# A change to a kernel

A Trainium2 kernel in Tile. Each change is traced through the code before it is run; then its result is given, and at the end why.

## The inputs

From the reference program:

~~~python
D_MODEL = 1024
BATCH = 1
SEQ = 2048
DEPTH = 1
GRID_W = 64
CTX_LEN = 256
D_MIX = D_MODEL
EPS = 1e-6
A_GROUPS = 4
A_WIDTH = D_MIX // 2
A_GROUP_DIM = A_WIDTH // A_GROUPS
CHUNK_A = 128
ROWS_PER_CHUNK = CHUNK_A // GRID_W
B_HEADS = 4
B_WIDTH = D_MIX - A_WIDTH
B_DV = B_WIDTH // B_HEADS
B_DK = B_DV // 2
B_KEY_WIDTH = B_HEADS * B_DK
GATE_RANK = 16
GATE_TAU = 16.0
CHUNK_B = 64
N_GROUPS = 8
EXPERTS_PER_GROUP = 8
N_EXPERTS = N_GROUPS * EXPERTS_PER_GROUP
TOP_K = 2
D_EXPERT = D_MODEL // 2
MOE_BLOCK = 128
OFF_AU = 0
OFF_AV = OFF_AU + A_WIDTH
OFF_BQ = OFF_AV + A_WIDTH
OFF_BR = OFF_BQ + B_KEY_WIDTH
OFF_BK = OFF_BR + B_WIDTH
OFF_BV = OFF_BK + B_KEY_WIDTH
OFF_BG = OFF_BV + B_WIDTH
D_IN = OFF_BG + 2 * GATE_RANK
kernel_name = 'hymba_gmlp_gla_hmoe_dit'
_drawn_inputs = setup_inputs
def setup_inputs(seed: int = 0) -> dict:
    key = jax.random.key(seed)
    ks = jax.random.split(key, 32)
    L, D = DEPTH, D_MODEL
    nrm = lambda k, shape, s: jax.random.normal(k, shape, jnp.float32) * s
    return {
        'x': nrm(ks[0], (BATCH, SEQ, D), 1.0),
        'c': nrm(ks[1], (BATCH, D), 1.0),
        'ctx': nrm(ks[2], (BATCH, CTX_LEN, D), 1.0),
        'c_ctx': nrm(ks[3], (D,), 1.0),
        'w_mod': nrm(ks[4], (L, D, 6 * D), 0.5 * D ** -0.5),
        'b_mod': nrm(ks[5], (L, 6 * D), 0.01),
        'g_norm1': 1.0 + nrm(ks[6], (L, D), 0.01),
        'w_in': nrm(ks[7], (L, D, D_IN), D ** -0.5),
        'ln_v_g': 1.0 + nrm(ks[8], (L, A_WIDTH), 0.01),
        'ln_v_b': nrm(ks[9], (L, A_WIDTH), 0.01),
        'w_sp': nrm(ks[10], (L, A_GROUPS, CHUNK_A, CHUNK_A), CHUNK_A ** -0.5),
        'b_sp': 1.0 + nrm(ks[11], (L, A_GROUPS, CHUNK_A), 0.01),
        'w_gate_up': nrm(ks[12], (L, 2, GATE_RANK, B_KEY_WIDTH), GATE_RANK ** -0.5),
        'b_gate': nrm(ks[13], (L, 2, B_KEY_WIDTH), 0.01),
        'g_gla': 1.0 + nrm(ks[14], (L, B_WIDTH), 0.01),
        'w_out': nrm(ks[15], (L, D_MIX, D), D_MIX ** -0.5),
        'g_norm2': 1.0 + nrm(ks[16], (L, D), 0.01),
        'w_router_g': nrm(ks[17], (L, D, N_GROUPS), D ** -0.5),
        'b_router_g': nrm(ks[18], (L, N_GROUPS), 0.01),
        'w_router_e': nrm(ks[19], (L, D, N_EXPERTS), D ** -0.5),
        'b_router_e': nrm(ks[20], (L, N_EXPERTS), 0.01),
        'w1': nrm(ks[21], (L, N_EXPERTS, D, D_EXPERT), D ** -0.5),
        'w3': nrm(ks[22], (L, N_EXPERTS, D, D_EXPERT), D ** -0.5),
        'w2': nrm(ks[23], (L, N_EXPERTS, D_EXPERT, D), D_EXPERT ** -0.5),
        'g_final': 1.0 + nrm(ks[24], (D,), 0.01),
    }
def setup_inputs(seed=0):
    import zlib
    import numpy as np
    out = dict(_drawn_inputs(seed))
    spreads = {}
    factors = {'ctx': 6.405,
     'c_ctx': 8.0,
     'b_mod': 4.192,
     'g_norm1': 8.0,
     'ln_v_g': 8.0,
     'ln_v_b': 8.0,
     'b_sp': 8.0,
     'b_gate': 8.0,
     'g_gla': 8.0,
     'g_norm2': 8.0,
     'b_router_g': 8.0,
     'b_router_e': 25.258,
     'g_final': 31.505}
    for name, (base, spread) in spreads.items():
        noise = np.random.default_rng([zlib.crc32(name.encode()), seed]).standard_normal(out[name].shape)
        drawn = base * np.exp(spread * noise) if base else spread * noise
        out[name] = __import__('jax').numpy.asarray(drawn.astype(out[name].dtype))
    for name, factor in factors.items():
        out[name] = (out[name] * factor).astype(out[name].dtype)
    return out
~~~

## The kernel

This version passes the check below. Parts that the changes do not touch are left out, as marked.

~~~python
from contextlib import ExitStack
import concourse.bass as bass
import concourse.tile as tile
from concourse import mybir
from concourse._compat import with_exitstack
F32 = mybir.dt.float32
F32R = mybir.dt.float32r
BF = mybir.dt.bfloat16
I32 = mybir.dt.int32
U32 = mybir.dt.uint32
AF = mybir.ActivationFunctionType
OP = mybir.AluOpType
AX = mybir.AxisListType
P = 128
S, D, LC = 2048, 1024, 256
KD = D // P
NT, NCT = S // P, LC // P
NP, NCP = NT // 2, NCT // 2
H, DK, DV, CB = 4, 64, 128, 64
G, NE, EG, F = 8, 64, 8, 512
KF = F // P
EPS = 1e-6
RS_C = 2.0 ** -65.56
@with_exitstack
def kernel_body(ctx: ExitStack, tc: tile.TileContext, a: dict, out: bass.AP):
# ... lines 26 to 28 left out
    const = ctx.enter_context(tc.tile_pool(name="const", bufs=1))
    dram = ctx.enter_context(tc.tile_pool(name="dram", bufs=1, space=bass.MemoryType.DRAM))
    ps1 = ExitStack()
    psp = ps1.enter_context(tc.tile_pool(name="ps", bufs=1, space=bass.MemoryType.PSUM))
    wa = ctx.enter_context(tc.tile_pool(name="wa", bufs=14))
    wb = ctx.enter_context(tc.tile_pool(name="wb", bufs=16))
    p1s = ExitStack()
    p1k = p1s.enter_context(tc.tile_pool(name="p1k", bufs=1))
    p1x = p1s.enter_context(tc.tile_pool(name="p1x", bufs=4))
    NB = {"tp": 2, "mm": 4, "aux": 2}
    def pt(tag, shape, name):
        return psp.tile(list(shape), F32, name=name, tag=tag, bufs=NB[tag])
    def dt(name, shape):
        return dram.tile(list(shape), F32, name=name)
# ... lines 43 to 51 left out
    def rsqrt(sm, dst, src, scale, n):
        x = sm.tile([P, n], F32, name="rs_x", tag=f"rs_x{n}", bufs=2)
        t = sm.tile([P, n], F32, name="rs_t", tag=f"rs_t{n}", bufs=2)
        vec.tensor_scalar(x, src, scale, EPS, op0=OP.mult, op1=OP.add)
        vec.tensor_scalar(t.bitcast(I32), x.bitcast(I32), 1, 0x7FFFFFFF,
                          op0=OP.logical_shift_right, op1=OP.bitwise_xor)
        vec.tensor_scalar(dst, t, RS_C, None, op0=OP.mult)
        for _ in range(3):
            vec.scalar_tensor_tensor(t, dst, -0.5, dst, op0=OP.mult, op1=OP.mult)
            vec.tensor_tensor(t, t, x, op=OP.mult)
            vec.scalar_tensor_tensor(dst, t, 1.5, dst, op0=OP.add, op1=OP.mult)
    def split_w(raw, hi, lo):
        act.activation(hi, raw, AF.Copy)
        vec.tensor_tensor(lo, raw, hi.bitcast(F32), op=OP.subtract)
    def mm3(o, lh, ll, wh, wl, start, stop):
        pe.matmul(o, lh, wh, start=start, stop=False)
        pe.matmul(o, lh, wl, start=False, stop=False)
        pe.matmul(o, ll, wh, start=False, stop=stop)
    def wraw(stg, src, n, per, cols, tag="x", bufs=2):
        out_ = []
        for k0 in range(0, n, per):
            m = min(per, n - k0)
            raw = stg.tile([P, m, cols], F32, name="raw", tag=tag, bufs=bufs)
            sp.dma_start(out=raw, in_=src[:, k0:k0 + m])
            out_.append(raw)
        return out_
    def wsplit1(raw, wp, hs, ls):
        m, cols = raw.shape[1], raw.shape[2]
        hi = wp.tile([P, m, cols], F32R, name="hi", tag="w")
        lo = wp.tile([P, m, cols], F32R, name="lo", tag="w")
        split_w(raw, hi, lo)
        hs += [hi[:, i] for i in range(m)]
        ls += [lo[:, i] for i in range(m)]
    def cload(name, shape, src=None, dt=F32, p=const):
        t = p.tile(list(shape), dt, name=name)
        sp.dma_start(out=t, in_=a[name] if src is None else src)
        return t
    es = ExitStack()
    wk = es.enter_context(tc.tile_pool(name="p1a", bufs=1))
    XT = {}
    def xload(pr):
        isc = pr < 0
        XT[pr] = []
        for t in range(2):
            x = wk.tile([P, D], F32, name="x", tag="x", bufs=2)
            r0 = (2 * (pr + NCP if isc else pr) + t) * P
            sp.dma_start(out=x, in_=(a["ctx"] if isc else a["x"])[r0:r0 + P])
            XT[pr].append(x)
    cs = cload("cs", [P, KD, 2])
# ... lines 101 to 103 left out
    sig = const.tile([P, KD, 2], F32, name="sig")
    act.activation(sig, cs, AF.Silu)
    aT = const.tile([P, KD, 2], F32, name="aT")
    shT = const.tile([P, KD, 2], F32, name="shT")
    mrow = wa.tile([2, 2, 512], F32, name="mrow0", tag="w"), wa.tile([2, 2, 512], F32, name="mrow1", tag="w")
    bmod = wa.tile([2, D], F32, name="bmod0", tag="w"), wa.tile([2, D], F32, name="bmod1", tag="w")
    for half in range(2):
        sp.dma_start(out=bmod[half], in_=a["b_mod"][:, half * D:(half + 1) * D].to_broadcast([2, D]))
    g1T = cload("g1T", [P, KD], p=p1k)
    mtile = [wb.tile([P, D], F32, name="wt", tag="w") for _ in range(2 * KD)]
# ... lines 114 to 118 left out
    wup = p1k.tile([33, H, 2, DK], F32, name="wup")
# ... lines 120 to 125 left out
    dec = p1k.tile([P, 2 * (NT + NCT), H], F32, name="dec")
# ... lines 127 to 129 left out
    zgT = [wk.tile([33, P], F32, name=f"zgT{i}") for i in range(2)]
    for z in zgT:
        vec.memset(z[32:33], 1.0)
    sf = [wk.tile([64, 512], F32, name=f"sf{i}") for i in range(2)]
    vec.memset(sf[0], 0.0)
    tt = wk.tile([P, 4, P], F32, name="tt")
    wsp = wk.tile([P, 4, P], F32, name="wsp")
    lng = wk.tile([P, 4], F32, name="lng")
    nsf = 0
    def xnorm(pr):
        ss = wk.tile([P, 2], F32, name="ss", tag="ss")
        for t in range(2):
            sq = wk.tile([P, D], BF, name="sq", tag="ke")
            act.activation(sq, XT[pr][t], AF.Square, accum_out=ss[:, t:t + 1])
        rs = wk.tile([P, 2], F32, name="rs", tag="rs")
        rsqrt(wk, rs, ss, 1.0 / D, 2)
        for t in range(2):
            vec.tensor_scalar(XT[pr][t], XT[pr][t], rs[:, t:t + 1], None, op0=OP.mult)
    XH, XL = {}, {}
    def xhl_new(pr, g):
        for X, n in ((XH, "xh"), (XL, "xl")):
            if g == 0:
                X[pr] = []
            X[pr].append(p1x.tile([P, 2, 256], F32R, name=n, tag=n))
        return XH[pr][-1], XL[pr][-1]
    def xtr(pr, g):
        isc = pr < 0
# ... lines 157 to 162 left out
        xf = wk.tile([P, 2, 256], F32, name="xf", tag="xf", bufs=2)
        j = 1 if isc else 0
        for i in range(2):
            c = 2 * g + i
# ... lines 167 to 169 left out
        if not isc:
            pool.dma_start(out=xD[pr, :, 2 * g:2 * g + 2], in_=xf)
    KG, PV, KZ, VV, LA, PB, PR, KDt, KE = ({} for _ in range(9))
    def lhs(pr, t, k):
        ts = slice(t * P, (t + 1) * P)
        return XH[pr][k // 2][:, k % 2, ts], XL[pr][k // 2][:, k % 2, ts]
    def kv_mm(pr, t, k0, k1):
        ti = 2 * pr + t
        if k0 == 0:
            KG[ti] = pt("mm", [P, 288], "kg")
            PV[ti] = pt("mm", [P, 512], "pv")
        for k in range(k0, k1):
            lh, ll = lhs(pr, t, k)
            mm3(KG[ti], lh, ll, kgh[k], kgl[k], k == 0, k == KD - 1)
            mm3(PV[ti], lh, ll, vh[k], vl[k], k == 0, k == KD - 1)
        if k1 == KD:
            KZ[ti] = wk.tile([P, 288], F32, name="kz", tag="kz", bufs=2)
            act.activation(KZ[ti], KG[ti], AF.Copy)
            VV[ti] = wk.tile([P, 512], F32, name="vv", tag="vv", bufs=2)
# ... lines 189 to 191 left out
    def zg_t(ti):
        pz = pt("tp", [32, P], "pz")
        pe.transpose(pz, KZ[ti][:, 256:288], ident)
        vec.tensor_copy(zgT[ti % 2][0:32], pz)
    def lg_mm(ti):
        lg = pt("aux", [P, 512], "lg")
        pe.matmul(lg, zgT[ti % 2], wup_f, start=True, stop=True)
        LA[ti] = wk.tile([P, 512], F32, name="la", tag="la")
        e1 = wk.tile([P, 512], F32, name="e1", tag="e1")
        act.activation(e1, lg, AF.Abs)
        act.activation(e1, e1, AF.Exp, scale=-1.0)
        act.activation(e1, e1, AF.Ln, bias=1.0)
        vec.scalar_tensor_tensor(LA[ti], lg, 0.0, e1, op0=OP.min, op1=OP.subtract)
    def pb_mm(ti):
        isc = ti < 0
        ci = 2 * (ti + NCT)
        la = LA[ti]
        lav = la.rearrange("p (h d k) -> p d h k", h=H, d=2)
        pr_ = pt("aux", [P, 2, H, DK], "pr_")
        pe.matmul(pr_[:, 0], str_f, lav[:, 0], start=True, stop=True)
        pe.matmul(pr_[:, 1], str_b, lav[:, 1], start=True, stop=True)
        if not isc:
            pb = pt("aux", [P, 2, H, DK], "pb")
            pe.matmul(pb[:, 0], tri_f, lav[:, 0], start=True, stop=True)
            pe.matmul(pb[:, 1], tri_b, lav[:, 1], start=True, stop=True)
        pd = pt("tp", [P, H, 2], "pd")
        for h in range(H):
            pe.matmul(pd[:, h], la[:, h * P:(h + 1) * P], chm, start=True, stop=True)
        kk = KZ[ti][:, 0:256].rearrange("p (h k) -> p h k", h=H)
        er = wk.tile([P, 2, H, DK], F32, name="er", tag="er")
        act.activation(er, pr_, AF.Exp)
        KDt[ti] = wk.tile([P, H, 2, DK], F32, name="kd", tag="kd")
        for d in range(2):
            vec.tensor_tensor(KDt[ti][:, :, d], kk, er[:, d], op=OP.mult)
        if not isc:
            en = wk.tile([P, 2, H, DK], F32, name="en", tag="e1")
            act.activation(en, pb, AF.Exp, scale=-1.0)
            KE[ti] = wk.tile([P, H, 2, DK], F32, name="ke", tag="ke")
            for d in range(2):
                vec.tensor_tensor(KE[ti][:, :, d], kk, en[:, d], op=OP.mult)
            eb = wk.tile([P, 512], F32, name="eb", tag="eb")
# ... lines 233 to 235 left out
    def pk_tr(ti):
        pk = pt("aux", [P, 512], "pk")
        for h in range(H):
            pe.transpose(pk[:, h * P:(h + 1) * P], KE[ti][:, h].rearrange("p d k -> p (d k)"), ident)
        kt = wk.tile([P, 512], F32, name="kt", tag="kt")
        vec.tensor_copy(kt, pk)
        pool.dma_start(out=kveD[ti, :, 0:512], in_=kt)
    def pkv_mm(ti):
        nonlocal nsf
        ci = 2 * (ti + NCT)
        for c in range(2):
            cc = slice(64 * c, 64 * c + 64)
            pkv = pt("aux", [P, 512], "pkv")
            for h in range(H):
                hs = slice(h * P, (h + 1) * P)
                pe.matmul(pkv[:, hs], KDt[ti][cc, h].rearrange("p d k -> p (d k)"), VV[ti][cc, hs],
                          start=True, stop=True)
            s0, s1 = sf[nsf % 2], sf[(nsf + 1) % 2]
            nsf += 1
            if ti >= 0:
                pool.dma_start(out=sD[2 * ti + c], in_=s0)
            kb = wk.tile([P, 512], F32, name="kb", tag="kb", bufs=2)
# ... lines 258 to 263 left out
    PU, PAV, GU, GA = {}, {}, {}, {}
    def u_mm(pr, cp, i):
        if i == 0:
            PU[pr, cp] = pt("mm", [P, 2, 256], "pu")
        cs_ = slice((2 * cp + i) * P, (2 * cp + i + 1) * P)
        for k in range(KD):
            mm3(PU[pr, cp][:, i], uh[k][:, cs_], ul[k][:, cs_], XH[pr][k // 2][:, k % 2], XL[pr][k // 2][:, k % 2],
                k == 0, k == KD - 1)
    def u_gelu(pr, cp):
        GU[cp] = wk.tile([P, 2, 256], F32, name="gu", tag="gu", bufs=2)
        act.activation(GU[cp], PU[pr, cp], AF.Gelu_apprx_tanh)
    def av_mm(pr, t, k0, k1):
        if k0 == 0:
            PAV[t] = pt("mm", [P, 512], "pav")
        for k in range(k0, k1):
            lh, ll = lhs(pr, t, k)
            mm3(PAV[t], lh, ll, ah[k], al[k], k == 0, k == KD - 1)
    def av_ln(t):
        ga = GA[t] = wk.tile([P, 4, P], F32, name="ga", tag="ga", bufs=2)
        act.activation(ga, PAV[t], AF.Gelu_apprx_tanh)
        st = wk.tile([P, 4, 6], F32, name="st", tag="st")
        mv = wk.tile([P, 4, 2], F32, name="mv", tag="mv")
# ... lines 286 to 289 left out
        rs = wk.tile([P, 4], F32, name="rs4", tag="rs4")
# ... lines 291 to 293 left out
    def psx_mm(pr, t):
        ti, ga = 2 * pr + t, GA[t]
        ts = slice(t * P, (t + 1) * P)
        psx = pt("aux", [P, 4, P], "psx")
        for g in range(4):
            pe.matmul(psx[:, g], ga[:, g], wsp[:, g], start=True, stop=True)
        mf = wk.tile([P, 4, P], F32, name="mf", tag="mf")
        for g in range(4):
            vec.scalar_tensor_tensor(mf[:, g], psx[:, g], lng[:, g:g + 1], tt[:, g], op0=OP.mult, op1=OP.add)
        for cp in range(2):
            vec.tensor_tensor(mf[:, 2 * cp:2 * cp + 2], mf[:, 2 * cp:2 * cp + 2], GU[cp][:, :, ts], op=OP.mult)
        pool.dma_start(out=mxD[ti, :, 0:4], in_=mf)
    xnorm(-1)
    pm = {}
    for half in range(2):
        for j in range(2):
            pm[j] = pt("mm", [P, 512], "pm")
        for k in range(KD):
            for j in range(2):
                pe.matmul(pm[j][0:2], sig[:, k], mtile[half * KD + k][:, j * 512:(j + 1) * 512],
                          start=k == 0, stop=k == KD - 1)
        for j in range(2):
            vec.tensor_tensor(mrow[half][:, j], pm[j][0:2], bmod[half][:, j * 512:(j + 1) * 512], op=OP.add)
    pmt = pt("aux", [P, 16, 2], "pmt")
    for c in range(16):
        pe.transpose(pmt[:, c], mrow[c // 8][:, (c // 4) % 2, (c % 4) * P:(c % 4 + 1) * P], ident[0:2, 0:2])
    vec.tensor_copy(shT, pmt[:, 0:KD])
    vec.scalar_tensor_tensor(aT, pmt[:, KD:], 1.0, g1T[:, :, None].to_broadcast([P, KD, 2]), op0=OP.add, op1=OP.mult)
    kgs = [lambda i=i: wsplit1(raw_kg[i], wa, kgh, kgl) for i in range(3)]
    vs = [lambda i=i: wsplit1(raw_v[i], wa, vh, vl) for i in range(4)]
    for f in (kgs[0], vs[0], vs[1], kgs[1], vs[2], kgs[2], vs[3]):
        f()
# ... lines 326 to 329 left out
    def ua_load(i):
        src, k = (a["w_u"], i) if i < KD else (a["w_av"], i - KD)
        raw = wk.tile([P, 512], F32, name="raw", tag="gu" if i % 4 < 2 else "ga", bufs=2)
        sp.dma_start(out=raw, in_=src[:, k])
        raw_ua.append(raw)
    def ua_split(i):
        hs, ls = (uh, ul) if i < 4 else (ah, al)
        hi = wb.tile([P, 2, 512], F32R, name="hi", tag="w")
        lo = wb.tile([P, 2, 512], F32R, name="lo", tag="w")
        for j in range(2):
            split_w(raw_ua[2 * i + j], hi[:, j], lo[:, j])
            hs.append(hi[:, j])
            ls.append(lo[:, j])
    lnb = wk.tile([P, 512], F32, name="lnb", tag="eb")
    bsp = wk.tile([1, 512], F32, name="bsp", tag="mf")
# ... lines 345 to 366 left out
    for g in range(4):
        pe.matmul(ptt[:, g], lnb[:, g * P:(g + 1) * P], wsp[:, g], start=True, stop=False)
        pe.matmul(ptt[:, g], ones[0:1], bsp[:, g * P:(g + 1) * P], start=False, stop=True)
    vec.tensor_copy(tt, ptt)
    ua_split(3)
# ... lines 372 to 378 left out
    for pr in range(NP):
# ... lines 380 to 382 left out
        if pr:
            psx_mm(pr - 1, 0)
        else:
            pkv_mm(-1)
        kv_mm(pr, 1, 0, 2)
# ... lines 388 to 394 left out
        if nx:
            xnorm(pr + 1)
        else:
            raw_q = wraw(wk, a["w_q"], KD, 4, 256)
            raw_r = wraw(wk, a["w_r"], KD, 2, 512)
# ... lines 400 to 417 left out
                pk_tr(t1)
            if g == 1:
                pkv_mm(t1)
            xtr(pr + 1, g)
        if pr + 2 < NP:
            xload(pr + 2)
        av_ln(0)
        av_ln(1)
    T = NT - 1
    av_mm(NP - 1, 0, 0, KD)
    for raw in raw_q:
        wsplit1(raw, wa, qh, ql)
    pk_tr(T)
    av_ln(0)
    av_mm(NP - 1, 1, 0, KD)
    pkv_mm(T)
    psx_mm(NP - 1, 0)
    av_ln(1)
    for raw in raw_r:
        wsplit1(raw, wa, rh, rl)
    QP, RP = {}, {}
    def q_mm(ti):
        QP[ti] = pt("mm", [P, 256], "pq")
        for k in range(KD):
            mm3(QP[ti], *lhs(ti // 2, ti % 2, k), qh[k], ql[k], k == 0, k == KD - 1)
    def r_mm(ti, k0, k1):
        if k0 == 0:
            RP[ti] = pt("mm", [P, 512], "prr")
        for k in range(k0, k1):
            mm3(RP[ti], *lhs(ti // 2, ti % 2, k), rh[k], rl[k], k == 0, k == KD - 1)
    q_mm(T)
    q_mm(T - 1)
    r_mm(T, 0, 4)
    psx_mm(NP - 1, 1)
    es.close()
    seq = [(0, k) for k in range(KD)]
    for e in range(NE):
        if e + 1 < NE:
            seq += [(e + 1, k) for k in range(KD)]
        seq += [(e, KD + k) for k in range(KF)]
    W, WT = {}, []
    NW, NR = 27, 28
    def wload(n):
        for m in range(len(W), min(n, len(seq))):
            if m < NR:
                WT.append((wa if m < 14 else wb if m < NW else wk).tile([P, D], F32, name=f"we{m}", tag="w" if m < NW else f"we{m}"))
            e, k = seq[m]
            W[e, k] = WT[m % NR]
            sp.dma_start(out=W[e, k], in_=a["w_e"][e, :, k * D:(k + 1) * D])
    es = ExitStack()
    wk = es.enter_context(tc.tile_pool(name="p1c", bufs=1))
    atf = wk.tile([P, H, P], F32, name="atf")
    atb = wk.tile([P, H, P], F32, name="atb")
    pool.memset(atf, 0.0)
    pool.memset(atb, 0.0)
    sc = [wk.tile([P, 512], F32, name=f"sc{i}") for i in range(5)]
    pool.memset(sc[0][64:128], 0.0)
    nsb = 0
    def back(ci):
        nonlocal nsb
        s0, s1 = sc[nsb % 5], sc[(nsb + 1) % 5]
        nsb += 1
        kb = wk.tile([P, 512], F32, name="kbb", tag="kbb", bufs=2)
        sp.dma_start(out=kb[64:128], in_=kvbD[ci])
        for h in range(H):
            hs = slice(h * P, (h + 1) * P)
            pool.tensor_scalar(s1[64:128, hs], s0[64:128, hs], dec[64:128, ci, h:h + 1], None, op0=OP.mult)
        pool.tensor_tensor(s1[64:128], s1[64:128], kb[64:128], op=OP.add)
    KVE, SS, QE, QT, AT, SR, PO, BO, XF = ({} for _ in range(9))
    def c_x(pr):
        XF[pr] = []
        for i in range(2):
            xf = wk.tile([P, 4, 256], F32, name="xfc", tag="x", bufs=2)
            sp.dma_start(out=xf, in_=xD[pr, :, 4 * i:4 * i + 4])
            XF[pr].append(xf)
    def c_split(pr, g):
        split_w(XF[pr][g // 2][:, 2 * (g % 2):2 * (g % 2) + 2], *xhl_new(pr, g))
    def c_kv(ti):
        KVE[ti] = [wk.tile([P, 512], F32, name=f"kve{i}", tag=f"kve{i}", bufs=2) for i in range(3)]
        for i in (2, 0, 1):
            sp.dma_start(out=KVE[ti][i], in_=kveD[ti, :, i * 512:(i + 1) * 512])
    def c_st(ti):
        SS[ti] = [None, None]
        for c in (1, 0):
            n = 2 * ti + c
            SS[ti][c] = sc[nsb % 5]
            sp.dma_start(out=sc[nsb % 5][0:64], in_=sD[n])
            if n:
                back(n + 2 * NCT)
    def c_q(ti):
        pq = QP[ti]
        qe = QE[ti] = wk.tile([P, H, 2, DK], F32, name="qe", tag="qe")
        ebv = KVE[ti][2].rearrange("p (d h k) -> p d h k", d=2, h=H)
        for d in range(2):
            vec.scalar_tensor_tensor(qe[:, :, d], pq.rearrange("p (h k) -> p h k", h=H), DK ** -0.5, ebv[:, d],
                                     op0=OP.mult, op1=OP.mult)
    def c_r(ti):
        SR[ti] = wk.tile([P, 512], F32, name="sr", tag="sr", bufs=2)
        act.activation(SR[ti], RP[ti], AF.Silu)
    def c_qt(ti):
        pqt = pt("tp", [P, H, P], "pqt")
        for h in range(H):
            pe.transpose(pqt[:, h], QE[ti][:, h].rearrange("p d k -> p (d k)"), ident)
        QT[ti] = wk.tile([P, H, P], F32, name="qt", tag="qt", bufs=2)
        act.activation(QT[ti], pqt, AF.Copy)
    def c_att(ti):
# ... lines 524 to 527 left out
        for h in range(H):
            pe.matmul(paf[:, h], kt[0:64, h], qt[0:64, h], start=True, stop=True)
        for h in range(H):
            pe.matmul(pab[:, h], kt[64:128, h], qt[64:128, h], start=True, stop=True)
        vec.copy_predicated(atf, msk[:, 0:1].to_broadcast([P, H, P]), paf)
        vec.copy_predicated(atb, msk[:, 1:2].to_broadcast([P, H, P]), pab)
        AT[ti] = wk.tile([P, H, P], F32, name="at", tag="at")
        vec.tensor_tensor(AT[ti], atf, atb, op=OP.add)
    def c_o(ti):
        po = PO[ti] = pt("aux", [P, H, P], "po")
        qt = QT[ti]
        for h in range(H):
            hs = slice(h * P, (h + 1) * P)
            pe.matmul(po[:, h], AT[ti][:, h], KVE[ti][1][:, hs], start=True, stop=False, skip_group_check=True)
            for c in range(2):
                pe.matmul(po[64 * c:64 * c + 64, h], qt[:, h, 64 * c:64 * c + 64], SS[ti][c][:, hs],
                          start=False, stop=True, skip_group_check=True)
        ss = wk.tile([P, H], F32, name="ss4", tag="ss4")
        jk = wk.tile([P, H, P], BF, name="jk", tag="mfc")
        for h in range(H):
            act.activation(jk[:, h], po[:, h], AF.Square, accum_out=ss[:, h:h + 1])
        rs = wk.tile([P, H], F32, name="rs4c", tag="rs4c")
        rsqrt(wk, rs, ss, 1.0 / DV, H)
        bo = BO[ti] = wk.tile([P, H, P], F32, name="bo", tag="bo")
# ... lines 552 to 554 left out
    def c_bt(ti):
        pbt = pt("tp", [P, H, P], "pbt")
        for h in range(H):
            pe.transpose(pbt[:, h], BO[ti][:, h], ident)
        mf = wk.tile([P, H, P], F32, name="mfc", tag="mfc")
        for h in range(H):
            act.activation(mf[:, h], pbt[:, h], AF.Copy, scale=ggl[:, h:h + 1])
        pool.dma_start(out=mxD[ti, :, 4:8], in_=mf)
    MW, RO = {}, {}
    def mod2_load(i):
        for k in range(2 * i, 2 * i + 2):
            wt = MW[k // KD, k % KD] = wb.tile([P, D], F32, name="wt2", tag="w")
            sp.dma_start(out=wt, in_=a["w_modB"][k // KD, k % KD])
    macc = None
    g1b = wk.tile([P, D], F32, name="g1b")
    def mod2(i):
        nonlocal macc
        grp, k0 = i // 4, (i % 4) * 2
        if k0 == 0:
            macc = wk.tile([P, D], F32, name="macc", tag="macc")
            vec.memset(macc, 0.0)
            sp.dma_start(out=macc[0:1], in_=a["b_mod"][:, (2 + grp) * D:(3 + grp) * D])
        for k in range(k0, k0 + 2):
            wt = MW.pop((grp, k))
            vec.scalar_tensor_tensor(macc, wt, sig[:, k, 0:1], macc, op0=OP.mult, op1=OP.add)
    def mod2_mm(i):
        grp, k0 = i // 4, (i % 4) * 2
        if k0 == 6:
            bct = g1b if grp == 0 else wa.tile([P, D], F32, name="bct", tag="w")
            if grp == 2:
                gn2 = wb.tile([P, D], F32, name="gn2", tag="w")
                sp.dma_start(out=gn2, in_=a["g_norm2"].to_broadcast([P, D]))
            for j in range(2):
                c = slice(j * 512, (j + 1) * 512)
                pm = pt("mm", [P, 512], "pm2")
                pe.matmul(pm, ones, macc[:, c], start=True, stop=True)
                if grp == 2:
                    vec.scalar_tensor_tensor(bct[:, c], pm, 1.0, gn2[:, c], op0=OP.add, op1=OP.mult)
                else:
                    vec.tensor_copy(bct[:, c], pm)
            if grp:
                pool.dma_start(out=bcD[grp:grp + 1], in_=bct[0:1])
    oh_, ol_ = [], []
    def wo_load(k):
        RO[k] = wa.tile([P, D], F32, name="rawo", tag="w")
        sp.dma_start(out=RO[k], in_=a["w_o"][:, k])
        pool.tensor_tensor(RO[k], RO[k], g1b, op=OP.mult)
    def wo(k):
        raw = RO.pop(k)
        hi = wb.tile([P, D], F32R, name="hi", tag="w")
        lo = wb.tile([P, D], F32R, name="lo", tag="w")
        split_w(raw, hi, lo)
        oh_.append(hi)
        ol_.append(lo)
# ... lines 609 to 661 left out
    MX = {}
    mf = wk.tile([P, KD, P], F32, name="mfd", tag="x", bufs=2)
    sp.dma_start(out=mf, in_=mxD[T])
    MX[T] = [wa.tile([P, KD, P], F32R, name=f"mx{i}", tag="w") for i in range(2)]
# ... lines 666 to 668 left out
    coh = const.tile([P, NE], F32, name="coh")
    vec.memset(coh, 0.0)
    es = ExitStack()
    wk = es.enter_context(tc.tile_pool(name="p1d", bufs=1))
    bc = [wk.tile([P, D], F32, name=f"bc{i}") for i in range(2)]
    wr = wk.tile([P, KD, G + NE], F32, name="wr")
    br = wk.tile([P, G + NE], F32, name="br")
    XR, HH, HN, HT = ({} for _ in range(4))
    def d_load(ti):
        mf = wk.tile([P, KD, P], F32, name="mfd", tag="x", bufs=2)
        sp.dma_start(out=mf, in_=mxD[ti])
        mh = wk.tile([P, KD, P], F32R, name="mhd", tag="mhd", bufs=2)
        ml = wk.tile([P, KD, P], F32R, name="mld", tag="mld", bufs=2)
        act.activation(mh, mf, AF.Copy)
        pool.tensor_tensor(ml, mf, mh.bitcast(F32), op=OP.subtract)
        MX[ti] = mh, ml
    def d_x(ti):
        x = XR[ti] = wk.tile([P, D], F32, name="xd", tag="xd", bufs=2)
        sp.dma_start(out=x, in_=a["x"][ti * P:(ti + 1) * P])
# ... lines 688 to 692 left out
    ti_f = wk.tile([P, 512, 2], F32, name="ti_f", tag="hn")
    pool.iota(ti_f[:, :, 0].rearrange("p (a b) -> p a b", b=P), pattern=[[0, 4], [1, P]], base=S,
              channel_multiplier=0, allow_small_or_imprecise_dtypes=True)
    pool.memset(ti_f[:, :, 1], 0.0)
    for i in range(2):
        pool.dma_start(out=tabD.rearrange("(p i r) c -> i p (r c)", p=P, i=2)[i],
                       in_=ti_f.rearrange("p r c -> p (r c)"))
    zz = wk.tile([P, D], F32, name="zz", tag="hd", bufs=2)
    pool.memset(zz, 0.0)
    pool.dma_start(out=accD[S:S + P], in_=zz)
    tok = wk.tile([P, NT], F32, name="tok")
    pool.iota(tok, pattern=[[P, NT]], base=0, channel_multiplier=1, allow_small_or_imprecise_dtypes=True)
    def d_mix(ti, j):
        mh, ml = MX[ti]
        if j == 0:
            HH[ti] = wk.tile([P, D], F32, name="hd", tag="hd", bufs=2)
        c = slice(j * 512, (j + 1) * 512)
        pm = pt("mm", [P, 512], "pmx")
        for k in range(KD):
            mm3(pm, mh[:, k], ml[:, k], oh_[k][:, c], ol_[k][:, c], k == 0, k == KD - 1)
        vec.tensor_tensor(HH[ti][:, c], pm, XR[ti][:, c], op=OP.add)
    def d_norm(ti):
        h = HH[ti]
        pool.dma_start(out=accD[ti * P:(ti + 1) * P], in_=h)
        ss = wk.tile([P, 1], F32, name="ssd", tag="ssd")
        act.activation(XR[ti], h, AF.Square, accum_out=ss)
        rs = wk.tile([P, 1], F32, name="rsd", tag="rsd")
        rsqrt(wk, rs, ss, 1.0 / D, 1)
        hn = HN[ti] = wk.tile([P, D], F32, name="hn", tag="hn")
        vec.scalar_tensor_tensor(hn, h, rs, a2b, op0=OP.mult, op1=OP.mult)
        pool.tensor_tensor(hn, hn, sh2b, op=OP.add)
        pool.dma_start(out=hnD[ti * P:(ti + 1) * P], in_=hn)
    def d_tr(ti):
        ht = HT[ti] = wk.tile([P, KD, P], F32, name="ht", tag="ht")
        for q in range(2):
            tp = pt("tp", [P, 4, P], "tpd")
            for i in range(4):
                c = 4 * q + i
                pe.transpose(tp[:, i], HN[ti][:, c * P:(c + 1) * P], ident)
            act.activation(ht[:, 4 * q:4 * q + 4], tp, AF.Copy)
    RT = {}
    sm = lambda n, w=1, dt=F32: wk.tile([P, w], dt, name=n, tag=n)
    def d_route(ti):
# ... lines 736 to 739 left out
        L = wk.tile([P, G + NE], F32, name="L", tag="L")
# ... lines 741 to 748 left out
        og, mk = sm("og", 8), wk.tile([P, G, EG], F32, name="mk", tag="mk")
# ... lines 750 to 768 left out
        oh = [wk.tile([P, NE], F32, name=f"oh{i}", tag=f"oh{i}") for i in range(2)]
# ... lines 770 to 773 left out
        ot = wk.tile([P, NE], F32, name="ot", tag="ot")
        vec.tensor_tensor(ot, oh[0], oh[1], op=OP.add)
        RT[ti] = e2, se, ot, oh, ef
    def d_rank(ti):
        e2, se, ot, oh, ef = RT[ti]
        dn, g0 = sm("dn"), sm("g0")
        prk = pt("aux", [P, NE], "prk")
        pe.matmul(prk, low, ot, start=True, stop=False)
        pe.matmul(prk, ones, coh, start=False, stop=True)
        vec.scalar_tensor_tensor(dn, e2, 1.0, se, op0=OP.add, op1=OP.mult)
        vec.reciprocal(g0, dn)
        pairs = [wk.tile([P, 2], F32, name=f"pair{i}", tag=f"pair{i}", bufs=2) for i in range(2)]
# ... lines 786 to 790 left out
        for i in range(2):
            rk, rr, ri = sm(f"rk{i}"), sm(f"rr{i}"), wk.tile([P, 1], I32, name=f"ri{i}", tag=f"ri{i}", bufs=2)
# ... lines 793 to 798 left out
    for it in range(NT):
# ... lines 800 to 803 left out
        if it == 4:
            wload(14)
        d_mix(ti, 0)
        if it >= 3:
# ... lines 808 to 822 left out
    idx = const.tile([P, NB2], I32, name="idx")
    gate = const.tile([P, NB2], F32, name="gate")
    nblk = const.tile([1, NE], I32, name="nblk")
    which = const.tile([1, NE + 1], I32, name="which")
    ps1.close()
    es = ExitStack()
    psp = es.enter_context(tc.tile_pool(name="pse", bufs=2, space=bass.MemoryType.PSUM))
    wk = es.enter_context(tc.tile_pool(name="moe", bufs=1))
    g2b = wk.tile([P, D], F32, name="g2b")
    xgr = [wk.tile([P, D], F32R, name=f"xg{i}", tag=f"xg{i}") for i in range(2)]
    xgr.append(wb.tile([P, D], F32R, name="xg2", tag="w"))
    xqr = [wk.tile([P, D], F32R, name="xq0"), wb.tile([P, D], F32R, name="xq1", tag="w")]
    xg, xq = ([x.bitcast(F32) for x in xs] for xs in (xgr, xqr))
    y2 = wb.tile([P, D], F32, name="y2", tag="w")
    for x in xg + xq:
        pool.memset(x, 0.0)
    wload(NR)
    sp.dma_start(out=g2b, in_=bcD[3:4].to_broadcast([P, D]))
    tb = wk.tile([NE, 2 * P, 2], F32, name="tb", tag="ye")
    sp.dma_start(out=tb.rearrange("e s c -> e (s c)"), in_=tabD.rearrange("(e r) c -> e (r c)", e=NE)[:, 0:4 * P])
    pi = psp.tile([P, 2, 2, NE], F32, name="pi", tag="py")
# ... lines 844 to 846 left out
    pc = psp.tile([P, NE], F32, name="pc", tag="th")
    pe.matmul(pc, ones, coh, start=True, stop=True)
    vec.tensor_copy(idx, pi[:, 0].rearrange("p b e -> p (b e)"))
    vec.tensor_copy(gate, pi[:, 1].rearrange("p b e -> p (b e)"))
    ci_ = wk.tile([1, NE], I32, name="ci_")
    vec.tensor_scalar(ci_, pc[0:1], float(P - 1), None, op0=OP.add)
    vec.tensor_scalar(nblk, ci_, 7, None, op0=OP.logical_shift_right)
    mor = wk.tile([1, NE + 2], F32, name="mor", tag="sh2")
    pair = wk.tile([1, NE + 1], F32, name="pair", tag="she")
    vec.memset(mor, 0.0)
    vec.tensor_scalar(mor[:, 1:NE + 1], pc[0:1], float(P), None, op0=OP.is_gt)
    vec.scalar_tensor_tensor(pair, mor[:, 1:], -2.0, mor[:, 0:NE + 1], op0=OP.mult, op1=OP.mult)
    vec.scalar_tensor_tensor(pair, mor[:, 0:NE + 1], 3.0, pair, op0=OP.mult, op1=OP.add)
    vec.tensor_tensor(which, pair, mor[:, 1:], op=OP.add)
    col = lambda t, e: t[:, e:e + 1]
    BOUND = "a count of at most S rows over blocks of P"
    def gath(x, ix):
        pool.indirect_dma_start(out=x, out_offset=None, in_=hnD,
                                in_offset=bass.IndirectOffsetOnAxis(ap=ix, axis=0),
                                bounds_check=S - 1, oob_is_err=False)
    xhl = [wk.tile([P, KD, P], F32R, name=n) for n in ("xhe", "xle")]
    def xprep(x, hl):
        xh, xl = hl
        tp = [psp.tile([P, 4, P], F32, name="tpe", tag="tpe") for _ in range(2)]
        for c in range(KD):
            pe.transpose(tp[c // 4][:, c % 4], x[:, c * P:(c + 1) * P], ident)
        for q in range(2):
            qs = slice(4 * q, 4 * q + 4)
            act.activation(xh[:, qs], tp[q], AF.Copy)
            vec.tensor_tensor(xl[:, qs], tp[q], xh[:, qs].bitcast(F32), op=OP.subtract)
        return hl
    def wsplit(raw, i, u, bufs):
        wh = wk.tile([P, 512], F32R, name="whe", tag="whe" + u, bufs=bufs)
        wl = wk.tile([P, 512], F32R, name="wle", tag="wle" + u, bufs=bufs)
        split_w(raw[:, i * 512:(i + 1) * 512], wh, wl)
        return wh, wl
    def splits(seq, n, split):
        pos = {v: i for i, v in enumerate(seq)}
        done, m = {}, 0
        def get(*v, n=n):
            nonlocal m
            while m < min(pos[v] + n, len(seq)):
                done[seq[m]] = split(*seq[m])
                m += 1
            return done.pop(v) if n > 1 else None
        get.split = lambda: m // 2
        return get
    LA, LX, LH = 6, 3, 4
    half = lambda l: [(e, k, i) for e, k in l for i in range(2)]
    ahead = splits(half(seq), LA, lambda e, k, i: wsplit(W[e, k], i, "", LA))
    def again(e, k0, k1):
        return splits(half([(e, k) for k in range(k0, k1)]), LX, lambda e, k, i: wsplit(W[e, k], i, "2", LX))
    def reload(e, k, i):
        wh = wk.tile([P, 512], F32R, name="whe", tag="whe2", bufs=LX)
        wl = wk.tile([P, 512], F32R, name="wle", tag="wle2", bufs=LX)
        raw = y2[:, F:]
        pool.dma_start(out=raw, in_=a["w_e"][e, :, k * D + i * 512:k * D + (i + 1) * 512])
        split_w(raw, wh, wl)
        return wh, wl
    def mm1(e, xx, ws=ahead, th=None):
        xh, xl = xx
        pa = [psp.tile([P, F], F32, name="pa", tag="pa") for _ in range(2)]
        for k in range(KD):
            if k == 2 and th is not None:
                hsplit(th, hx)
            for i in range(2):
                mm3(pa[i], xh[:, k], xl[:, k], *ws(e, k, i), k == 0, k == KD - 1)
        return pa
    def glu(pa, sh=None):
        if sh is None:
            sh = wk.tile([P, F], F32, name="she", tag="she")
        act.activation(sh, pa[0], AF.Silu)
        vec.tensor_tensor(sh, sh, pa[1], op=OP.mult)
        return sh
    hx = [wk.tile([P, KF, P], F32R, name=n) for n in ("hhe", "hle")]
    def hprep(sh, hx):
        th = psp.tile([P, KF, P], F32, name="th", tag="th")
        for i in range(KF):
            pe.transpose(th[:, i], sh[:, i * P:(i + 1) * P], ident)
        if hx is not None:
            hsplit(th, hx)
        return th
    def hsplit(th, hx):
        hh, hl = hx
        act.activation(hh, th, AF.Copy)
        vec.tensor_tensor(hl, th, hh.bitcast(F32), op=OP.subtract)
    def mm2(e, hx, py, k0, k1, ws=ahead):
        hh, hl = hx
        for k in range(k0, k1):
            for i in range(2):
                mm3(py[i], hh[:, k], hl[:, k], *ws(e, KD + k, i), k == 0, k == KF - 1)
    def pyt(tag="py"):
        return [psp.tile([P, 512], F32, name="py", tag=tag) for _ in range(2)]
    def yevac(py, gt, y=None):
        if y is None:
            y = wk.tile([P, D], F32, name="ye", tag="ye")
        for i in range(2):
            act.activation(y[:, i * 512:(i + 1) * 512], py[i], AF.Copy, scale=gt)
        pool.tensor_tensor(y, y, g2b, op=OP.mult)
        return y
    def scat(y, ix):
        pool.indirect_dma_start(out=accD, out_offset=bass.IndirectOffsetOnAxis(ap=ix, axis=0),
                                in_=y, in_offset=None, bounds_check=S + P - 1, oob_is_err=True,
                                compute_op=OP.add)
    sh2 = wk.tile([P, F], F32, name="sh2", tag="sh2")
    hx2 = [wk.tile([P, KF, P], F32R, name=n) for n in ("hh2", "hl2")]
    def more(e):
        n = nc.values_load(nblk[0:1, e:e + 1], engines=[mybir.EngineType.Pool], min_val=0, max_val=S // P,
                           skip_runtime_bounds_check_because=BOUND)
        with tc.If(n > 1, preferred_fallthrough_block=False):
            gath(xq[e % 2], col(idx, NE + e))
    def extra1(e, x, ws, sh):
        xh, xl = (t.rearrange("p (k n) -> p k n", k=KD) for t in (xgr[e % 3], xqr[e % 2]))
        tp = [psp.tile([P, 4, P], F32, name="tpx", tag="pa") for _ in range(2)]
        for c in range(KD):
            pe.transpose(tp[c // 4][:, c % 4], x[:, c * P:(c + 1) * P], ident)
        for q in range(2):
            ws(e, 0, q, n=1)
            qs = slice(4 * q, 4 * q + 4)
            act.activation(xh[:, qs], tp[q], AF.Copy)
            vec.tensor_tensor(xl[:, qs], tp[q], xh[:, qs].bitcast(F32), op=OP.subtract)
        glu(mm1(e, (xh, xl), ws), sh)
    def extra2(e, sh, hx, ws, ix, gt):
        ws(e, KD, 1, n=1)
        hprep(sh, hx)
        py = pyt("pa")
        mm2(e, hx, py, 0, KF, ws)
        scat(yevac(py, gt, y2), ix)
    def count(t, e, m):
        return nc.values_load(t[0:1, e:e + 1], min_val=0, max_val=m, skip_runtime_bounds_check_because=BOUND)
    def extras(e):
        x = xq[(e + 1) % 2]
        w = count(which, e + 1, 3)
        with tc.If(w > 0, preferred_fallthrough_block=False):
            if e >= 0:
                with tc.If(w > 1, preferred_fallthrough_block=False):
                    extra2(e, sh2, hx2, again(e, KD, KD + KF), col(idx, NE + e), col(gate, NE + e))
            if e + 1 < NE:
                with tc.If(w < 3, preferred_fallthrough_block=True):
                    extra1(e + 1, x, again(e + 1, 0, KD), sh2)
                    n = count(nblk, e + 1, S // P)
                    with tc.If(n > 2, preferred_fallthrough_block=False):
                        with tc.For_i(2, n, 1) as i:
                            tb2 = wk.tile([P, 2], F32, name="tb2")
                            pool.dma_start(out=tb2, in_=tabD[bass.ds(i * P + (e + 1) * S, P)])
                            ix2 = wk.tile([P, 1], I32, name="ix2")
                            pool.tensor_copy(ix2, tb2[:, 0:1])
                            gath(x, ix2)
                            rl2 = lambda *v, n=0: None if n else reload(*v)
                            extra1(e + 1, x, rl2, y2[:, 0:F])
                            extra2(e + 1, y2[:, 0:F], hx2, rl2, ix2, tb2[:, 1:2])
    for e in range(3):
        gath(xg[e], col(idx, e))
        if e < 2:
            more(e)
    sh = glu(mm1(0, xprep(xg[0], xhl)))
    xx = xprep(xg[1], xhl)
    th = hprep(sh, None)
    extras(-1)
    done = KD
    wload(min(done, ahead.split()) + NR)
    gath(xg[0], col(idx, 3))
    more(2)
    for e in range(NE):
        if e + 1 < NE:
            sh = glu(mm1(e + 1, xx, th=th))
        else:
            hsplit(th, hx)
        py = pyt()
        mm2(e, hx, py, 0, 1, lambda e, k, i: ahead(e, k, i, n=LH - i))
        extras(e)
        if e + 2 < NE:
            xx = xprep(xg[(e + 2) % 3], xhl)
        if e + 4 < NE:
            gath(xg[(e + 4) % 3], col(idx, e + 4))
        if e + 3 < NE:
            more(e + 3)
        done += KD + KF
        wload(min(done, ahead.split()) + NR)
        mm2(e, hx, py, 1, 2)
        wload(min(done, ahead.split()) + NR)
        mm2(e, hx, py, 2, 3)
        wload(min(done, ahead.split()) + NR)
        if e + 1 < NE:
            th = hprep(sh, None)
        mm2(e, hx, py, 3, KF)
        scat(yevac(py, col(gate, e)), col(idx, e))
    es.close()
    with tc.tile_pool(name="fin", bufs=1) as wk:
        gf = wk.tile([P, D], F32, name="gf")
        hf = [wk.tile([P, D], F32, name=f"hf{i}") for i in range(NT)]
        for h, ti in zip(hf, range(NT)):
            sp.dma_start(out=h, in_=accD[ti * P:(ti + 1) * P])
            if ti == 1:
                sp.dma_start(out=gf, in_=a["g_final"].to_broadcast([P, D]))
        for g in range(0, NT, 2):
            ss = wk.tile([P, 2], F32, name="ssf", tag="ssf", bufs=2)
            for i in range(2):
                sq = wk.tile([P, D], BF, name="sqf", tag="sqf")
                act.activation(sq, hf[g + i], AF.Square, accum_out=ss[:, i:i + 1])
            rs = wk.tile([P, 2], F32, name="rsf", tag="rsf", bufs=2)
            rsqrt(wk, rs, ss, 1.0 / D, 2)
            for i in range(2):
                h = hf[g + i]
                vec.scalar_tensor_tensor(h, h, rs[:, i:i + 1], gf, op0=OP.mult, op1=OP.mult)
                sp.dma_start(out=out[(g + i) * P:(g + i + 1) * P], in_=h)
def _layout(inp):
    import numpy as np
    A = {k: np.asarray(v) for k, v in inp.items()}
    kmaj = lambda w: w.reshape(KD, P, -1).transpose(1, 0, 2)
    z = {}
    z["x"] = A["x"].reshape(S, D)
    z["ctx"] = A["ctx"].reshape(LC, D)
    z["cs"] = np.stack([A["c"].reshape(KD, P).T, A["c_ctx"].reshape(KD, P).T], axis=-1)
    wm = A["w_mod"][0].reshape(KD, P, 6, D).transpose(2, 0, 1, 3)
    z["w_modA"], z["w_modB"] = wm[0:2], wm[2:6]
    z["b_mod"] = A["b_mod"].reshape(1, 6 * D)
    z["g1T"] = A["g_norm1"][0].reshape(KD, P).T
    w = kmaj(A["w_in"][0])
    z["w_u"], z["w_av"], z["w_q"], z["w_r"] = w[:, :, 0:512], w[:, :, 512:1024], w[:, :, 1024:1280], w[:, :, 1280:1792]
    z["w_kg"] = np.concatenate([w[:, :, 1792:2048], w[:, :, 2560:2592]], axis=2)
    z["w_v"] = w[:, :, 2048:2560]
    z["lngT"] = A["ln_v_g"][0].reshape(4, P).T
    z["ln_v_b"] = A["ln_v_b"]
    z["w_spT"] = A["w_sp"][0].transpose(2, 0, 1)
    z["b_sp"] = A["b_sp"].reshape(1, 512)
# ... lines 1073 to 1079 left out
    w13 = np.concatenate([A["w1"][0].reshape(NE, KD, P, F), A["w3"][0].reshape(NE, KD, P, F)], axis=3)
    w2 = A["w2"][0].reshape(NE, KF, P, D)
    z["w_e"] = np.concatenate([w13, w2], axis=1).transpose(0, 2, 1, 3).reshape(NE, P, 12 * D)
    z["g_final"] = A["g_final"].reshape(1, D)
    j, i = np.meshgrid(np.arange(P), np.arange(P), indexing="ij")
    same = j // CB == i // CB
# ... lines 1086 to 1091 left out
    z["iota"] = np.tile(np.arange(NE, dtype=np.float32), (P, 1))
    return {k: np.ascontiguousarray(v) for k, v in z.items()}
def kernel(**inputs):
    import numpy as _np
    import concourse.bacc as _bacc
    import concourse.tile as _tile
    from concourse.bass_utils import run_bass_kernel_spmd as _run
    z = _layout(inputs)
    nc = _bacc.Bacc("TRN2", target_bir_lowering=False, num_devices=1)
    arrays, aps = {}, {}
    for name, v in z.items():
        arrays[f"in_{name}_dram"] = v
        aps[name] = nc.dram_tensor(f"in_{name}_dram", v.shape, mybir.dt.from_np(v.dtype), kind="ExternalInput").ap()
    out = nc.dram_tensor("out_0_dram", (S, D), F32, kind="ExternalOutput").ap()
    with _tile.TileContext(nc) as tc:
        kernel_body(tc, aps, out)
    r = _run(nc, [arrays], core_ids=[0])
    return _np.asarray(r.results[0]["out_0_dram"]).reshape(1, S, D)
~~~

## The check

Each version is built for the chip and then run in the instruction-level simulator with its race detector on. The run must end, and the outputs must be finite and agree with the reference within bounds. A version can fail by a data race, a semaphore race, a deadlock, NaN or inf, wrong values, a read of memory that it has not written, or a refusal by the build. The simulator fills memory that was never written with NaN and refuses most reads of bytes that still belong to an earlier tile. Tile gives a tile its slot at its first write; tiles of one tag take their slots in the order in which the code first writes them, while other ready work may be reordered; a deadlock over slots is found when the kernel is built.

## Change 1, to the kernel above

~~~diff
--- before.py
+++ after.py
@@ -456,7 +456,7 @@
             seq += [(e + 1, k) for k in range(KD)]
         seq += [(e, KD + k) for k in range(KF)]
     W, WT = {}, []
-    NW, NR = 27, 28
+    NW, NR = 27, 29
     def wload(n):
         for m in range(len(W), min(n, len(seq))):
             if m < NR:
@@ -891,14 +891,14 @@
             return done.pop(v) if n > 1 else None
         get.split = lambda: m // 2
         return get
-    LA, LX, LH = 6, 3, 4
+    LA, LX, LH = 7, 3, 4
     half = lambda l: [(e, k, i) for e, k in l for i in range(2)]
-    ahead = splits(half(seq), LA, lambda e, k, i: wsplit(W[e, k], i, "", LA))
+    ahead = splits(half(seq), 6, lambda e, k, i: wsplit(W[e, k], i, "", LA))
     def again(e, k0, k1):
-        return splits(half([(e, k) for k in range(k0, k1)]), LX, lambda e, k, i: wsplit(W[e, k], i, "2", LX))
+        return splits(half([(e, k) for k in range(k0, k1)]), LX, lambda e, k, i: wsplit(W[e, k], i, "", LA))
     def reload(e, k, i):
-        wh = wk.tile([P, 512], F32R, name="whe", tag="whe2", bufs=LX)
-        wl = wk.tile([P, 512], F32R, name="wle", tag="wle2", bufs=LX)
+        wh = wk.tile([P, 512], F32R, name="whe", tag="whe", bufs=LA)
+        wl = wk.tile([P, 512], F32R, name="wle", tag="wle", bufs=LA)
         raw = y2[:, F:]
         pool.dma_start(out=raw, in_=a["w_e"][e, :, k * D + i * 512:k * D + (i + 1) * 512])
         split_w(raw, wh, wl)
~~~

### Trace

1. The diff, in order.
   - `NR` 28 to 29: one more raw tile, `we28` in `wk`, and ring index `m % 29`.
   - `LA` 6 to 7: bufs of tags `whe` and `wle`.
   - `ahead`: its lookahead is now the literal 6, with bufs 7.
   - `again`: tags `whe`/`wle` in place of `whe2`/`wle2`, lookahead 3.
   - `reload`: the same tag move.

2. Space in the `moe` pool. Removed: 2 tags x 3 x 2048 = 12288 bytes. Added: 2 x 2048 for the seventh slots and 4096 for `we28`, 8192 in all. The total falls by 4096 bytes per partition.

3. Is `we28` taken from the right pool? `m < 14` gives `wa`, `m < 27` gives `wb`, and 27 and 28 give `wk`. The printed `wload(14)` stops before both; `wload(NR)` comes after `wk` becomes `moe`. Tag `we28` is its own, and the DMA writes the whole tile before any split reads it.

4. Ring by hand.
   - After `extras(-1)`: `done` = 8. `mm1(0)` ended at half 15, so m = 15+6 = 21 and `split()` = 10. `wload(8+29)` loads 28..36; entry 36 goes to `WT[7]`, old (0,7), whose last readers, `ahead` and `again(0,...)`, are already traced.
   - e=0: `mm1(1)` ends at half 31, m = 37, reading raw up to 18, which is loaded. `extras(0)` reads raw 8..19; overwritten so far are 0..7. Then `done` = 20, `split()` = 18, and the load reaches 46, overwriting up to 17, all split and past `extras(0)`.
   - Middle trip: after x entries are done, entry x+28 overwrites x-1, never x. `extras(e)` reads entries from the previous `done` upward, which are intact.
   - Last trip: `min(n, len(seq))` caps the loads. `extras(63)` skips `extra1` and reads only (63,8..11), resident. Closed.

5. Slots of `whe` at `extras(e)`, e >= 0. Let p be the last half of `mm1(e+1)`: m = p+6. The two gets of `mm2(...,0,1)` ask for p+1+4 and p+2+3 = p+5, so nothing is split. They pop p+1 and p+2; p+3, p+4 and p+5 stay live over the If. Of 7 slots 4 are free, and `again` keeps at most 3 live. At e=63 `ahead` holds no more than that. Closed.

6. `extras(-1)` differs. `mm1(0)` pops 0..15 with m = 21, so halves 16..20 stay live: 5 slots, 2 free. `again(0,0,KD)` wants 3 live: 5+3 = 8 against 7. Is that a deadlock?
   - `ws(e,0,0,n=1)` splits half 0 and `ws(e,0,1,n=1)` splits half 1, filling the two slots.
   - The first get in `mm1` writes split 2 before the matmuls of half 0 in code order. Split 2 waits for half 0's release, whose last readers are those three matmuls.
   - They need whe/wle 0 and `xh[:, 0]`, `xl[:, 0]`, all written earlier, and `pa`, whose earlier holders `tpx` are evacuated before. None needs split 2, and the tag order binds only first writes in `whe`. The matmuls are ready work, may be placed first, and free the slot.
   - Split 3 waits likewise for half 1, and so on to half 15. The lookahead shrinks to 2, and no cycle forms. One free slot would suffice.

7. The `For_i` in `extras(-1)`: the first `again` is exhausted (16 halves popped), leaving 2 free slots. `rl2` with n=1 returns None; otherwise `reload` makes one pair, consumed by the next `mm3`. Two slots suffice on every trip, and raw `y2[:, F:]` is disjoint from `y2[:, 0:F]`.

8. Inner tiles are freed out of order against the outer 5 or 3. A strict rotation would run into a held slot after 2 tiles. Tile's scheduler takes slots from a free pool, so held slots are passed over. This is the step with the most weight on allocator behaviour.

9. Sharing a tag over an If: a slot written by ACT and VectorE inside is written again outside, whether or not the branch ran. Do the orderings hold? The dependencies come from tile releases over all accessors, as for PSUM tag `pa`, used by outer `mm1` and inner `tpx`, `pa` and `pyt("pa")`. Outer halves live over the If have their own slots and are not touched inside.

10. Operands: `whe`/`wle` keep shape [128,512] and F32R, and the writers are still `split_w` on ACT and VectorE. The arithmetic and accumulation order are unchanged, so values are too.

11. Weighing. The riskiest access is split 2 in `extras(-1)` with only two free slots; it closes because `mm3(pa[i], xh[:, k], xl[:, k], *ws(e, k, i), ...)` for half 0 depends on no later split. Remaining doubt lies with free-slot choice across the If. The lines left out hold nothing that decides this. The forecast is a pass.

Verdict before the run: it passes the check (chance of passing: 85 in 100).

### Result

The version deadlocked.

~~~text
DeadlockException: Deadlock detected!
Tile whe_11316 (needed by I-11304, BassTileConditionalBlock from kernel.py::980) is waiting for a slot of tag 'whe' (without tag= or offset=, a tile's tag is its name) of pool 'moe' (bufs=7); only 5 of that tag's slots are held (by whe_11240, whe_11247, whe_11254, whe_11261, whe_11268), but this control-flow block can't start until as many are free as its body uses.
If the tiles on a line above must be live at the same time, raise bufs= for their tag or give some of them another tag.
  line 1106, in kernel: with _tile.TileContext(nc) as tc:
~~~

## Trying a fix

The conditional block that waits for `whe` cannot start until as many slots are free as its body uses; five of the seven are held. `mm1(0, ...)` pops halves 0 to 15 after splitting up to 15 + 6, so 16 to 20 stay live over `extras(-1)` and the matmuls that read them come only later. Step 6 counts the same two free slots but lets the body begin and shrink its lookahead; the block can't start until as many slots are free as its body uses. The lines that move `again` and `reload` onto `whe` and `wle` set this off. `wle` follows the same pattern. A repair must give the body slots that no outer half holds. One more shared slot leaves three free, and the body may use more; `extras(e)` would still have three halves held. Two slots of a separate tag suffice and leave room for `we28`.

~~~diff
--- before.py
+++ after.py
@@ -892,12 +892,12 @@
         get.split = lambda: m // 2
         return get
-    LA, LX, LH = 7, 3, 4
+    LA, LX, LH = 6, 2, 4
     half = lambda l: [(e, k, i) for e, k in l for i in range(2)]
     ahead = splits(half(seq), 6, lambda e, k, i: wsplit(W[e, k], i, "", LA))
     def again(e, k0, k1):
-        return splits(half([(e, k) for k in range(k0, k1)]), LX, lambda e, k, i: wsplit(W[e, k], i, "", LA))
+        return splits(half([(e, k) for k in range(k0, k1)]), LX, lambda e, k, i: wsplit(W[e, k], i, "2", LX))
     def reload(e, k, i):
-        wh = wk.tile([P, 512], F32R, name="whe", tag="whe", bufs=LA)
-        wl = wk.tile([P, 512], F32R, name="wle", tag="wle", bufs=LA)
+        wh = wk.tile([P, 512], F32R, name="whe", tag="whe2", bufs=LX)
+        wl = wk.tile([P, 512], F32R, name="wle", tag="wle2", bufs=LX)
         raw = y2[:, F:]
         pool.dma_start(out=raw, in_=a["w_e"][e, :, k * D + i * 512:k * D + (i + 1) * 512])
~~~

No half in `whe2` or `wle2` is live when a block starts, so outer halves no longer block it. With `LX` at 2, each get splits one half ahead, after the matmuls that free its slot; the two `n=1` splits also fit. Space is 6 x 4096 + 2 x 4096 + 4096 = 36864 bytes, equal to the passing kernel's 9 x 4096. The 29-entry ring stays, overwriting only finished entries. A second hidden fault in that ring is the small remaining risk. Chance of passing: 93 in 100.

The patched version passed the check.

The run confirms that the build goes through and the check passes with the extras on their own tags, though the patched version was not run on a chip. The patch cures the fault. It gives up the shared tags and the seventh `whe`/`wle` slot, and cuts `LX` from 3 to 2, so fewer splits may run ahead in the extras. The 29-entry ring stays. The first run shows that the shared body used more than the two free slots, but neither run shows how many, and the byte total was not tested alone.

## Why change 1 failed

The deciding rule is in the message: a control-flow block starts only when its body's slots are free, so reuse inside the body cannot stand in for slots missing at entry. The matmuls that read the held halves are in `mm1(1, ...)`, after the block. Before the change, `again` and `reload` wrote tags of their own, `whe2` and `wle2`, which no outer half holds.

On a chip. The build stops while the instructions are being ordered, so no program exists and nothing reaches a chip.

The trace in hindsight. Step 6 had a sum that did not fit, "5+3 = 8 against 7", and dismissed it with "One free slot would suffice". It treated the splits and matmuls inside the `tc.If` as ordinary ready work, though the `If` is scheduled as a discrete unit. Steps 7 and 11 repeat the error, with "Two slots suffice" and with split 2 that "closes". The weight in step 8 fell on which free slot is chosen, and step 9 asked about ordering across the `If`; neither asked what the block needs at entry.

Step 5's count for e >= 0, three held and four free, holds as a count, but "Closed" does not follow: the printed gets keep at most three pairs live in code order, but the block can't start until as many slots are free as its body uses, which may be more than three, and no run got far enough to show whether the shared tag fits there. The byte sum of step 2 recounts correctly. Step 4 has one slip: `wload(NR)` has already loaded entries 0 to 28, so the load after `extras(-1)` brings 29 to 36. Its conclusion about the ring agrees with the passing run of the patched version.

To carry over. When tiles written inside a `tc.If` move to a tag whose outer tiles stay live across it, add the held slots to the number of slots that the body uses and compare with `bufs` at every call, the prologue call included; do not count on reuse inside the block to let it start with fewer.
